# A change to a kernel

A Trainium2 kernel in Tile. Each change is traced through the code before it is run; then its result is given, and at the end why.

## The inputs

From the reference program:

~~~python
D_MODEL = 1024
BATCH = 1
SEQ = 2048
DEPTH = 1
HEAD_DIM = 64
N_HEADS = 8
N_KV_HEADS = 2
GROUP = N_HEADS // N_KV_HEADS
WINDOW = 128
BLOCK = 128
ATTN_SCALE = HEAD_DIM ** -0.5
ATTN_WIDTH = N_HEADS * HEAD_DIM
KV_WIDTH = N_KV_HEADS * HEAD_DIM
CONV_GROUPS = 8
CONV_WIDTH = CONV_GROUPS * 64
CONV_K = 3
IN_WIDTH = ATTN_WIDTH + 2 * KV_WIDTH + 3 * CONV_WIDTH + 2 * D_MODEL
D_FF = 2816
FFN_CONV_K = 3
NORM_EPS = 1e-5
kernel_name = "hybrid_swa_sink_shortconv_gated_convffn"
_drawn_inputs = setup_inputs
def setup_inputs(seed: int = 0) -> dict:
    key = jax.random.key(seed)
    ks = jax.random.split(key, 16)
    f32 = jnp.float32
    def nrm(k, shape, scale):
        return jax.random.normal(k, shape, f32) * scale
    return {
        "x": nrm(ks[0], (BATCH, SEQ, D_MODEL), 1.0),
        "mix_norm": 1.0 + nrm(ks[1], (DEPTH, D_MODEL), 0.02),
        "w_in": nrm(ks[2], (DEPTH, D_MODEL, IN_WIDTH), D_MODEL ** -0.5),
        "b_in": nrm(ks[3], (DEPTH, IN_WIDTH), 0.02),
        "sinks": nrm(ks[4], (DEPTH, N_HEADS), 0.5),
        "conv_w": nrm(ks[5], (DEPTH, CONV_K, CONV_WIDTH), CONV_K ** -0.5),
        "w_attn_branch": nrm(ks[6], (DEPTH, ATTN_WIDTH, D_MODEL), ATTN_WIDTH ** -0.5),
        "w_conv_branch": nrm(ks[7], (DEPTH, CONV_WIDTH, D_MODEL), CONV_WIDTH ** -0.5),
        "w_out": nrm(ks[8], (DEPTH, D_MODEL, D_MODEL), D_MODEL ** -0.5),
        "ffn_norm": 1.0 + nrm(ks[9], (DEPTH, D_MODEL), 0.02),
        "w_up": nrm(ks[10], (DEPTH, D_MODEL, 2 * D_FF), D_MODEL ** -0.5),
        "ffn_conv_w": nrm(ks[11], (DEPTH, FFN_CONV_K, 2 * D_FF), FFN_CONV_K ** -0.5),
        "w_down": nrm(ks[12], (DEPTH, D_FF, D_MODEL), D_FF ** -0.5),
        "final_norm": 1.0 + nrm(ks[13], (D_MODEL,), 0.02),
    }
def setup_inputs(seed=0):
    import zlib
    import numpy as np
    out = dict(_drawn_inputs(seed))
    spreads = {}
    factors = {'mix_norm': 2.742, 'sinks': 64.0, 'ffn_norm': 12.036, 'final_norm': 7.532, 'b_in': 3.412}
    for name, (base, spread) in spreads.items():
        noise = np.random.default_rng([zlib.crc32(name.encode()), seed]).standard_normal(out[name].shape)
        drawn = base * np.exp(spread * noise) if base else spread * noise
        out[name] = __import__('jax').numpy.asarray(drawn.astype(out[name].dtype))
    for name, factor in factors.items():
        out[name] = (out[name] * factor).astype(out[name].dtype)
    return out
~~~

## The kernel

This version passes the check below. Parts that the changes do not touch are left out, as marked.

~~~python
from contextlib import ExitStack
import concourse.bass as bass
import concourse.tile as tile
from concourse import mybir
from concourse._compat import with_exitstack
from concourse.masks import make_identity
F32 = mybir.dt.float32
F32R = mybir.dt.float32r
ALU = mybir.AluOpType
AF = mybir.ActivationFunctionType
AX = mybir.AxisListType
P = 128
S = 2048
D = 1024
T = 512
NCH = S // T
NT = T // P
KD = D // P
NH, HD, G = 8, 64, 4
DFF = 2816
NF = DFF // P
EPS = 1e-5
# ... lines 23 to 102 stand in the diff
    def tick():
        for e in list(later):
            e[0] -= 1
# ... lines 106 to 119 stand in the diff
        nc.tensor.matmul(ps, al, bh, start=False, stop=stop)
# ... lines 121 to 132 stand in the diff
            return ps
        t = tmp(f"r{name}")
        nc.vector.tensor_tensor(out=t, in0=ps, in1=rb, op=ALU.mult)
        return t
    def split(dh, dl, src):
        nc.scalar.copy(out=dh, in_=src)
        nc.vector.tensor_sub(out=dl, in0=src, in1=dh.bitcast(F32))
    def split_bias(dh, dl, src, b):
        nc.scalar.activation(out=dh, in_=src, func=AF.Identity, bias=b)
        nc.vector.scalar_tensor_tensor(out=dl, in0=src, scalar=b, in1=dh.bitcast(F32), op0=ALU.add, op1=ALU.subtract)
    def split_scale(dh, dl, src, g):
        nc.scalar.activation(out=dh, in_=src, func=AF.Copy, scale=g)
        nc.vector.scalar_tensor_tensor(out=dl, in0=src, scalar=g, in1=dh.bitcast(F32), op0=ALU.mult, op1=ALU.subtract)
    def square_sum(acc, src, k):
        if k == 0:
            nc.scalar.activation(out=acc, in_=src, func=AF.Square)
            return
# ... lines 150 to 157 stand in the diff
        parts = [acc, *more]
        for t in range(n):
            for i, a in enumerate(parts):
                nc.tensor.matmul(ps[:, t:t + 1], a[:, t * P:(t + 1) * P], ones, start=i == 0, stop=i == len(parts) - 1)
        ms = p_s.tile([P, NT], F32, name=f"ms{name}", tag="ms")
        r = p_s.tile([P, NT], F32, name=f"r{name}", tag="r")
        nc.vector.tensor_scalar(out=ms[:, :n], in0=ps[:, :n], scalar1=1.0 / D, scalar2=EPS, op0=ALU.mult, op1=ALU.add)
        nc.gpsimd.tensor_tensor(out=r[:, :n], in0=ms[:, :n], in1=nhalf[:, :n], op=ALU.pow)
        return r[:, :n]
    def rstd_row(r, name, copy=True):
        pb = psum(f"rb{name}")
        n = r.shape[-1]
        for t in range(n):
# ... lines 171 to 205 stand in the diff
        return st, xT
    def mixer_inputs(c, xT, st):
        if c:
            nc.scalar.copy(out=kT[:, :, 0:P], in_=kT[:, :, T:T + P].bitcast(F32))
            nc.scalar.copy(out=vt[:, 0, :, :], in_=vt[:, NT, :, :].bitcast(F32))
        q = p_16.tile([P, 2, 4, T], F32R, name=f"q{c}", tag="t16")
        vT = tmp(f"vT{c}")
        rb = None
        def take_k(ps):
            for kv in range(2):
                r = ROWS[kv]
                split_bias(kT[r, kv, P:], kT[r, 2 + kv, P:], ps[r, :], bc[r, I_K:I_K + 1])
                nc.scalar.copy(out=kT[ROWS[1 - kv], kv, P:], in_=kT[r, kv, P:].bitcast(F32))
        def take_v(ps):
            nc.scalar.activation(out=vT, in_=ps, func=AF.Identity, bias=bc[:, I_V:I_V + 1])
        def take_q(j, ps):
            for kv in range(2):
# ... lines 223 to 233 stand in the diff
            p0 = project(c, I_Q, xT, "q0_0")
            r = rstd_tokens(acc, "a0")
            p1 = project(c, I_Q + 1, xT, "q0_1")
            rb = rstd_row(r, "a0")
            take_k(scaled(pk, rb, "k0"))
            take_v(scaled(pv, rb, "v0"))
            take_q(0, scaled(p0, rb, "q0_0"))
            take_q(1, scaled(p1, rb, "q0_1"))
        else:
            take_k(project(c, I_K, xT, f"k{c}"))
            take_v(project(c, I_V, xT, f"v{c}"))
            for j in range(2):
                take_q(j, project(c, I_Q + j, xT, f"q{c}_{j}"))
        take_q(2, project(c, I_Q + 2, xT, f"q{c}_2", rb))
        pv = psum(f"vp{c}")
        for t in range(NT):
            nc.tensor.transpose(pv[:, t * P:(t + 1) * P], vT[:, t * P:(t + 1) * P], ident)
        split(vt[:, 1:, 0::3, :], vt[:, 1:, 1:3, :], pv.rearrange("p (t k d) -> p t k d", t=NT, k=2))
        take_q(3, project(c, I_Q + 3, xT, f"q{c}_3", rb))
        return q, rb
    def scores(c, q, b):
# ... lines 255 to 261 stand in the diff
            for kv in range(2):
                ps = psum(f"sc{c}_{b}_{hp}_{kv}").rearrange("p (h n) -> p h n", h=2)
                for h in range(2):
                    nc.tensor.matmul(ps[:, h, k0:], q[:, kv, hp * 2 + h, qs], kT[:, kv, keys], start=True, stop=False)
                    nc.tensor.matmul(ps[:, h, k0:], q[:, kv, hp * 2 + h, qs], kT[:, 2 + kv, keys], start=False, stop=True)
                nc.vector.scalar_tensor_tensor(out=ss[kv][:, hp * 2:hp * 2 + 2, k0:256], in0=ps[:, :, k0:],
                                               scalar=SCALE, in1=mask[:, None, k0:].to_broadcast([P, 2, 256 - k0]),
                                               op0=ALU.mult, op1=ALU.add)
        for kv in range(2):
            s = ss[kv]
            nm = f"{c}_{b}_{kv}"
            m = p_s.tile([P, G], F32, name=f"m{nm}", tag="m")
            den = p_s.tile([P, G], F32, name=f"den{nm}", tag="den")
            rden = p_s.tile([P, G], F32, name=f"rden{nm}", tag="rden")
            nc.vector.tensor_reduce(out=m, in_=s[:, :, k0:], axis=AX.X, op=ALU.max, negate=True)
            for g in range(G):
                nc.scalar.activation(out=s[:, g, k0:], in_=s[:, g, k0:], func=AF.Exp, bias=m[:, g:g + 1],
                                     accum_out=den[:, g:g + 1])
            nc.vector.reciprocal(out=rden, in_=den)
            nc.vector.tensor_tensor(out=s[:, :, k0:256], in0=s[:, :, k0:256],
                                    in1=rden[:, :, None].to_broadcast([P, G, 256 - k0]), op=ALU.mult)
        return ss
    def weights_to_keys(c, b, ss):
        pts = {}
        for kv in range(2):
            for kb in range(1 if c == 0 and b == 0 else 0, 2):
# ... lines 288 to 294 stand in the diff
    def attend(c, b, pts, attn):
        o = tmp(f"o{c}_{b}")
        for kv in range(2):
            po = psum(f"po{c}_{b}_{kv}")
            mms = [(vt[:, b + kb, 2 * kv:2 * kv + 2, :].rearrange("p a d -> p (a d)"), pt[:, i, :])
                   for (kv_, kb), pt in pts.items() if kv_ == kv for i in range(2)]
            for n, (v, p) in enumerate(mms):
                nc.tensor.matmul(po, v, p, start=n == 0, stop=n == len(mms) - 1)
            mine, other = ROWS[kv], ROWS[1 - kv]
            nc.scalar.copy(out=o[mine, :], in_=po[other, :])
            nc.vector.tensor_tensor(out=o[mine, :], in0=po[mine, :], in1=o[mine, :], op=ALU.add)
        bs = slice(b * P, (b + 1) * P)
        split(attn[:, 0, :, bs], attn[:, 1, :, bs], o.rearrange("p (g t) -> p g t", g=G))
    def conv_tiles(c, xT, rb, conv):
        for ct in range(4):
            ps = project(c, I_CC + ct, xT, f"cc{c}_{ct}", rb)
            cc = tmp(f"ccs{c}_{ct}")
            nc.scalar.activation(out=cc, in_=ps, func=AF.Identity, bias=bc[:, I_CC + ct:I_CC + ct + 1])
            yield
            ps = project(c, I_CX + ct, xT, f"cx{c}_{ct}", rb)
            u = tmp(f"u{c}_{ct}", T + 2)
            if c:
                nc.scalar.copy(out=u[:, 0:2], in_=uh[:, ct, :])
            else:
                nc.gpsimd.memset(u[:, 0:2], 0.0)
            nc.vector.scalar_tensor_tensor(out=u[:, 2:], in0=ps, scalar=bc[:, I_CX + ct:I_CX + ct + 1], in1=cc,
# ... lines 321 to 329 left out
            nc.vector.scalar_tensor_tensor(out=y, in0=ps, scalar=bc[:, I_CB + ct:I_CB + ct + 1], in1=y, op0=ALU.add,
                                           op1=ALU.mult)
            split(conv[:, 0, ct, :], conv[:, 1, ct, :], y)
            yield
    def gate(c, i, xT, rb):
        ps = project(c, i, xT, f"g{c}_{i}", rb)
        t = tmp(f"sg{c}_{i}")
        nc.scalar.activation(out=t, in_=ps, func=AF.Sigmoid, bias=bc[:, i:i + 1])
        return t
    def mixer(c, xT, st):
        q, rb = mixer_inputs(c, xT, st)
        attn = p_16.tile([P, 2, 4, T], F32R, name=f"attn{c}", tag="t16")
        conv = p_16.tile([P, 2, 4, T], F32R, name=f"conv{c}", tag="t16")
        fill = conv_tiles(c, xT, rb, conv)
        next(fill)
        ss = scores(c, q, 0)
        for _ in range(3):
            next(fill)
        for b in range(1, NT):
            nxt = scores(c, q, b)
            pts = weights_to_keys(c, b - 1, ss)
            next(fill)
            attend(c, b - 1, pts, attn)
            for _ in range(2 if b < NT - 1 else 1):
                next(fill)
            ss = nxt
        sa = gate(c, I_GA, xT, rb)
# ... lines 357 to 365 stand in the diff
            nsa = gate(c, I_GA + j + 1, xT, rb) if j < 7 else None
            product(pa, wt, range(4), pairs(attn, 4))
# ... lines 368 to 516 stand in the diff
            w_down, final_norm):
    import numpy as np
    f = {k: np.asarray(v) for k, v in locals().items() if k != "np"}
    def heads(a):
        return a.reshape((2, G, HD) + a.shape[1:]).swapaxes(0, 1).reshape(a.shape)
    def cols(a):
        return a.reshape(KD, P, -1, P).transpose(2, 1, 0, 3).reshape(-1, P, 1024)
    def down(g):
        a = f["w_down"][0][GROUPS[g][0] * P:(GROUPS[g][-1] + 1) * P]
        n = FG[g]
        return a.reshape(n, P, n, 8 // n, P).transpose(2, 1, 3, 0, 4).reshape(n, P, 1024)
    w_in0 = f["w_in"][0]
    w_in0 = np.concatenate([heads(w_in0[:, :512].T).T, w_in0[:, 512:]], axis=1)
    b_in0 = np.concatenate([heads(f["b_in"][0][:512]), f["b_in"][0][512:]])
    branch = np.concatenate([heads(f["w_attn_branch"][0]), f["w_conv_branch"][0]], axis=0)
    w = np.concatenate([cols(w_in0), cols(branch), cols(f["w_out"][0]), cols(f["w_up"][0])]
                       + [down(g) for g in range(len(FG))])
    return {
        "x": f["x"][0].reshape(NCH, T, KD, P).transpose(0, 2, 3, 1),
        "w": w,
        "bcol": b_in0.reshape(34, P).T,
        "g1": f["mix_norm"][0].reshape(KD, P).T,
        "g2": f["ffn_norm"][0].reshape(KD, P).T,
        "gf": f["final_norm"].reshape(KD, P).T,
        "cw": f["conv_w"][0].reshape(3, 4, P).transpose(2, 1, 0).reshape(P, 12),
        "fcw": f["ffn_conv_w"][0].reshape(3, 2 * NF, P).transpose(2, 1, 0).reshape(P, 6 * NF),
        "sinks": f["sinks"].reshape(1, NH),
    }
def kernel(**inputs):
# ... lines 546 to 553 left out
    for name in _INS:
        a = _np.ascontiguousarray(laid[name])
        arrays[f"in_{name}_dram"] = a
        args.append(nc.dram_tensor(f"in_{name}_dram", a.shape, _mybir.dt.from_np(a.dtype), kind="ExternalInput").ap())
    for i, (shape, dtype) in enumerate(_OUTS):
        dt = _mybir.dt.from_np(_np.dtype(dtype))
        args.append(nc.dram_tensor(f"out_{i}_dram", shape, dt, kind="ExternalOutput").ap())
# ... lines 561 to 564 left out
~~~

## The check

Each version is built for the chip and then run in the instruction-level simulator with its race detector on. The run must end, and the outputs must be finite and agree with the reference within bounds. A version can fail by a data race, a semaphore race, a deadlock, NaN or inf, wrong values, a read of memory that it has not written, or a refusal by the build. The simulator fills memory that was never written with NaN and refuses most reads of bytes that still belong to an earlier tile. Tile gives a tile its slot at its first write; tiles of one tag take their slots in the order in which the code first writes them, while other ready work may be reordered; a deadlock over slots is found when the kernel is built.

## Change 1, to the kernel above

~~~diff
--- before.py
+++ after.py
@@ -23,80 +23,102 @@
 SCALE = HD ** -0.5
 NEG = -1e30
 ROWS = [slice(0, HD), slice(HD, 2 * HD)]
-FG = [2, 4, 4, 4, 4, 4]
+FG = [4, 4, 4, 4, 4, 2]
 W_IN, W_BR, W_OUT, W_UP, W_DN = 0, 34, 42, 50, 94
 I_Q, I_K, I_V, I_CB, I_CC, I_CX, I_GA, I_GC = 0, 4, 5, 6, 10, 14, 18, 26
 GROUPS = [list(range(sum(FG[:i]), sum(FG[:i + 1]))) for i in range(len(FG))]
 def _dn_tiles(g):
     n = FG[g]
     return [W_DN + GROUPS[g][0] + i for i in range(n)], 8 // n
-def _ffn_steps():
-    steps = [("up", 0, f) for f in GROUPS[0]]
-    for g in range(len(GROUPS)):
-        nxt = GROUPS[g + 1] if g + 1 < len(GROUPS) else []
-        if nxt:
-            steps.append(("up", g + 1, nxt[0]))
-        steps.append(("down", g, None))
-        steps += [("up", g + 1, f) for f in nxt[1:]]
-    return steps
-FFN_STEPS = _ffn_steps()
-def _chunk_order():
+def _mixer_order():
     o = [I_K, I_V] + [I_Q + j for j in range(4)]
     for ct in range(4):
         o += [I_CC + ct, I_CX + ct, I_CB + ct]
     for j in range(8):
         o += [I_GA + j, I_GC + j, W_BR + j]
-    o += [W_OUT + i for i in range(8)]
-    for kind, g, f in FFN_STEPS:
-        o += [W_UP + f, W_UP + NF + f] if kind == "up" else _dn_tiles(g)[0]
+    return o + [W_OUT + i for i in range(8)]
+def _ffn_order():
+    o = []
+    for f in range(NF):
+        o.append(("A", f))
+        if f:
+            o.append(("S4", f - 1))
+        o += [("S21", f), ("S3", f)]
+    o.append(("S4", NF - 1))
+    for g in range(len(GROUPS)):
+        o += _dn_tiles(g)[0]
     return o
 @with_exitstack
 def layer_kernel(ctx: ExitStack, tc: tile.TileContext, x, w, bcol, g1, g2, gf, cw, fcw, sinks, out):
     nc = tc.nc
     const = ctx.enter_context(tc.tile_pool(name="const", bufs=1))
-    p_x = ctx.enter_context(tc.tile_pool(name="xT", bufs=1))
-    p_16 = ctx.enter_context(tc.tile_pool(name="t16", bufs=4))
-    p_wr = ctx.enter_context(tc.tile_pool(name="wr", bufs=2))
+    p_16 = ctx.enter_context(tc.tile_pool(name="t16", bufs=6))
     p_wh = ctx.enter_context(tc.tile_pool(name="wh", bufs=4))
-    p_4 = ctx.enter_context(tc.tile_pool(name="b4", bufs=8))
-    p_t = ctx.enter_context(tc.tile_pool(name="tmp", bufs=7))
-    p_r = ctx.enter_context(tc.tile_pool(name="rows", bufs=1))
     p_s = ctx.enter_context(tc.tile_pool(name="small", bufs=4))
     p_ps = ctx.enter_context(tc.tile_pool(name="ps", bufs=8, space=bass.MemoryType.PSUM))
+    p_d = ctx.enter_context(tc.tile_pool(name="dram", bufs=1, space=bass.MemoryType.DRAM))
+    pool = {}
     def psum(name):
         return p_ps.tile([P, 512], F32, name=name, tag="ps")
     def tmp(name, n=512):
-        return p_t.tile([P, n], F32, name=name, tag="tmp")
-    def load_stage(c):
-        st = p_16.tile([P, KD, T], F32, name=f"xst{c}", tag="t16")
-        for k in range(KD):
-            nc.sync.dma_start(out=st[:, k, :], in_=x[c, k])
-        return st
+        what = "tmp" if "tmp" in pool else "e"
+        return pool[what].tile([P, n], F32, name=name, tag=what)
+    def dram(name, shape, dt=F32):
+        return p_d.tile(shape, dt, name=name, tag=name)
     def load_const(ap, shape, name):
         t = const.tile(shape, F32, name=name)
         nc.sync.dma_start(out=t, in_=ap)
         return t
-    kT = const.tile([P, 4, P + T], F32R, name="kT")
-    vt = const.tile([P, NT + 1, 4, HD], F32R, name="vt")
-    uh = const.tile([P, 4, 2], F32, name="uh")
-    fh = const.tile([P, 2 * NF, 2], F32, name="fh")
-    fe = const.tile([P, 2 * NF, 2], F32, name="fe")
-    nc.gpsimd.memset(uh, 0.0)
-    nc.gpsimd.memset(kT[:, 2:, :].bitcast(F32), 0.0)
-    order = [(c, i) for c in range(NCH) for i in _chunk_order()]
+    h_d = [[dram(f"hd{c}_{k}", [P, T]) for k in range(KD)] for c in range(NCH)]
+    hn_d = [[dram(f"hnd{c}_{k}", [P, T]) for k in range(KD)] for c in range(NCH)]
+    up_d = [[dram(f"upd{d}_{i}", [P, 2, 4, T]) for i in range(7)] for d in range(2)]
+    act_d = [[[dram(f"actd{d}_{n}_{g}", [P, 2, FG[g], T]) for g in range(len(FG))] for n in range(2)]
+             for d in range(2)]
+    order = [(c, i) for c in range(NCH) for i in _mixer_order()] + [(NCH + d, i) for d in range(2) for i in _ffn_order()]
     ready = {}
+    pairs_raw = {}
     state = {"next": 0, "use": 0}
-    LOOK = 2
+    def raw_tile(name):
+        return pool["wr"].tile([P, 1024], F32, name=name, tag="wr")
     def fetch(parts=1):
         n = state["next"]
         state["next"] = n + 1
-        raw = p_wr.tile([P, 1024], F32, name=f"wr{n}", tag="wr")
         ready[n] = t = p_wh.tile([P, 2, 1024], F32R, name=f"wh{n}", tag="wh")
-        for i in range(parts):
-            cut = slice(i * 1024 // parts, (i + 1) * 1024 // parts)
-            nc.sync.dma_start(out=raw[:, cut], in_=w[order[n][1], :, cut])
+        where, i = order[n]
+        if isinstance(i, tuple):
+            yield fetch_sums(t, where, *i)
+            return
+        raw = raw_tile(f"wr{n}")
+        for p in range(parts):
+            cut = slice(p * 1024 // parts, (p + 1) * 1024 // parts)
+            nc.sync.dma_start(out=raw[:, cut], in_=w[i, :, cut])
             split(t[:, 0, cut], t[:, 1, cut], raw[:, cut])
             yield
+    def fetch_sums(t, where, kind, f):
+        lo, hi = slice(0, 512), slice(512, 1024)
+        nm = f"{where}_{f}"
+        if kind == "A":
+            r1, r2 = raw_tile(f"wra{nm}"), raw_tile(f"wrb{nm}")
+            pairs_raw[where, f] = [r1, r2]
+            nc.sync.dma_start(out=r1, in_=w[W_UP + f])
+            nc.sync.dma_start(out=r2, in_=w[W_UP + NF + f])
+            split(t[:, 0, :], t[:, 1, :], r1)
+        elif kind == "S21":
+            r1, r2 = pairs_raw[where, f]
+            s = raw_tile(f"ws{nm}")
+            pairs_raw[where, f].append(s)
+            nc.vector.tensor_tensor(out=s[:, hi], in0=r2[:, lo], in1=r2[:, hi], op=ALU.add)
+            nc.vector.tensor_tensor(out=s[:, lo], in0=s[:, hi], in1=r1[:, lo], op=ALU.add)
+            split(t[:, 0, :], t[:, 1, :], s)
+        elif kind == "S3":
+            r1, r2, s = pairs_raw[where, f]
+            s3 = pool["e"].tile([P, 512], F32, name=f"ws3{nm}", tag="e")
+            nc.vector.tensor_tensor(out=s3, in0=r1[:, lo], in1=r2[:, lo], op=ALU.add)
+            split(t[:, 0, lo], t[:, 1, lo], s3)
+            nc.vector.tensor_tensor(out=r2[:, lo], in0=s[:, lo], in1=r1[:, hi], op=ALU.add)
+        else:
+            r2 = pairs_raw.pop((where, f))[1]
+            split(t[:, 0, :], t[:, 1, :], r2)
     later = []
     def after(n, step):
         later.append([n, step])
@@ -106,14 +128,19 @@
             if e[0] < 0:
                 later.remove(e)
                 e[1]()
-    def weights(c, i):
+    def weights(c, i, look=None):
         tick()
         n = state["use"]
         assert order[n] == (c, i), (order[n], c, i)
         state["use"] = n + 1
-        while state["next"] <= min(n + LOOK, len(order) - 1):
+        look = look or (2 if c < NCH else 3)
+        while state["next"] <= min(n + look, len(order) - 1):
+            if order[state["next"]][0] >= NCH and "e" not in pool:
+                break
             list(fetch())
-        return ready.pop(n).rearrange("p s (k n) -> p s k n", k=KD)
+        return ready.pop(n)
+    def wtile(c, i, look=None):
+        return weights(c, i, look).rearrange("p s (k n) -> p s k n", k=KD)
     def mm3(ps, ah, al, bh, bl, start, stop):
         nc.tensor.matmul(ps, ah, bh, start=start, stop=False)
         nc.tensor.matmul(ps, ah, bl, start=False, stop=False)
@@ -121,12 +148,12 @@
     def product(ps, wt, ws, srcs):
         for n, (wi, src) in enumerate(zip(ws, srcs)):
             mm3(ps, wt[:, 0, wi, :], wt[:, 1, wi, :], src[0], src[1], n == 0, n == len(srcs) - 1)
-    def pairs(t, n):
+    def pairs(t, n=4):
         return [(t[:, 0, k, :], t[:, 1, k, :]) for k in range(n)]
     def project(c, i, xT, name, rb=None):
-        wt = weights(c, i)
+        wt = wtile(c, i)
         ps = psum(name)
-        product(ps, wt, range(KD), pairs(xT, KD))
+        product(ps, wt, range(KD), [x for t in xT for x in pairs(t)])
         return scaled(ps, rb, name)
     def scaled(ps, rb, name):
         if rb is None:
@@ -150,8 +177,10 @@
         sq = tmp("sq")[:, :src.shape[-1]]
         nc.scalar.activation(out=sq, in_=src, func=AF.Square)
         nc.vector.tensor_tensor(out=acc, in0=acc, in1=sq, op=ALU.add)
+    def row_tile(name, tag, bufs=1):
+        return pool["rows"].tile([P, T], F32, name=name, tag=tag, bufs=bufs if "tmp" in pool else 1)
     def new_acc(name):
-        return p_r.tile([P, T], F32, name=name, tag="acc")
+        return row_tile(name, "acc")
     def rstd_tokens(acc, name, more=()):
         ps = psum(f"ss{name}")
         n = acc.shape[-1] // P
@@ -171,35 +200,42 @@
             nc.tensor.transpose(pb[:, t * P:(t + 1) * P], r[:, t:t + 1].to_broadcast([P, P]), ident)
         if not copy:
             return pb[:, :n * P]
-        rb = p_r.tile([P, T], F32, name=f"rbs{name}", tag="rb", bufs=2)
+        rb = row_tile(f"rbs{name}", "rb", 2)
         nc.scalar.copy(out=rb[:, :n * P], in_=pb[:, :n * P])
         return rb[:, :n * P]
     def rstd_later(acc, name, use, n=1):
         after(n, lambda: (lambda r: after(1, lambda: use(rstd_row(r, name))))(rstd_tokens(acc, name)))
-    def norm1_scale(c, st):
+    def norm1_sums(c):
         acc = new_acc(f"acca{c}")
         for k in range(KD):
-            square_sum(acc, st[:, k, :], k)
-        def scale(rb):
-            for k in range(KD):
-                nc.vector.scalar_tensor_tensor(out=st[:, k, :], in0=st[:, k, :], scalar=g1c[:, k:k + 1], in1=rb,
-                                               op0=ALU.mult, op1=ALU.mult)
-        rstd_later(acc, f"a{c}", scale)
-    def norm1_split(c, st):
-        xT = p_x.tile([P, 2, KD, T], F32R, name=f"xnT{c}", tag="xT")
+            t = tmp(f"xs{c}_{k}")
+            nc.sync.dma_start(out=t, in_=x[c, k])
+            square_sum(acc, t, k)
+            yield
+        rows = {}
+        rstd_later(acc, f"a{c}", lambda rb: rows.update(rb=rb))
+        yield rows
+    def norm1_split(c, rows):
+        xT = x_tiles(c)
         for k in range(KD):
-            split(xT[:, 0, k, :], xT[:, 1, k, :], st[:, k, :])
-        return xT
+            t = tmp(f"xn{c}_{k}")
+            nc.sync.dma_start(out=t, in_=x[c, k])
+            nc.vector.scalar_tensor_tensor(out=t, in0=t, scalar=g1c[:, k:k + 1], in1=rows["rb"], op0=ALU.mult,
+                                           op1=ALU.mult)
+            split(xT[k // 4][:, 0, k % 4, :], xT[k // 4][:, 1, k % 4, :], t)
+            yield xT
+    def x_tiles(c):
+        return [p_16.tile([P, 2, 4, T], F32R, name=f"xnT{c}_{i}", tag="t16") for i in range(2)]
     def first_loads():
         st = p_16.tile([P, KD, T], F32, name="xst0", tag="t16")
-        xT = p_x.tile([P, 2, KD, T], F32R, name="xnT0", tag="xT")
+        xT = x_tiles(0)
         fetches = [fetch(4), fetch(4)]
         for k in range(KD):
             if k % 2 == 0:
                 for f in fetches:
                     next(f)
             nc.sync.dma_start(out=st[:, k, :], in_=x[0, k])
-            split_scale(xT[:, 0, k, :], xT[:, 1, k, :], st[:, k, :], g1c[:, k:k + 1])
+            split_scale(xT[k // 4][:, 0, k % 4, :], xT[k // 4][:, 1, k % 4, :], st[:, k, :], g1c[:, k:k + 1])
         for f in fetches:
             list(f)
         list(fetch())
@@ -223,11 +259,11 @@
                 r = ROWS[kv]
                 split_bias(q[r, kv, j, :], q[ROWS[1 - kv], kv, j, :], ps[r, :], bc[r, I_Q + j:I_Q + j + 1])
         if c == 0:
-            wk, wv = weights(c, I_K), weights(c, I_V)
+            wk, wv = wtile(c, I_K), wtile(c, I_V)
             pk, pv = psum("k0"), psum("v0")
             for k in range(KD):
                 for wt, ps in ((wk, pk), (wv, pv)):
-                    mm3(ps, wt[:, 0, k, :], wt[:, 1, k, :], xT[:, 0, k, :], xT[:, 1, k, :], k == 0, k == KD - 1)
+                    mm3(ps, wt[:, 0, k, :], wt[:, 1, k, :], *pairs(xT[k // 4])[k % 4], k == 0, k == KD - 1)
             acc = new_acc("acca0")
             for k in range(KD):
                 square_sum(acc, st[:, k, :], k)
@@ -255,7 +291,7 @@
         k0 = P if c == 0 and b == 0 else 0
         keys = slice(b * P + k0, b * P + 256)
         qs = slice(b * P, (b + 1) * P)
-        ss = [p_4.tile([P, G, 257], F32, name=f"s{c}_{b}_{kv}", tag="b4") for kv in range(2)]
+        ss = [pool["b4"].tile([P, G, 257], F32, name=f"s{c}_{b}_{kv}", tag="b4") for kv in range(2)]
         for kv in range(2):
             nc.scalar.copy(out=ss[kv][:, :, 256], in_=sinkb[:, kv * G:(kv + 1) * G])
         for hp in range(2):
@@ -288,7 +324,7 @@
                 ps = psum(f"pt{c}_{b}_{kv}_{kb}")
                 for g in range(G):
                     nc.tensor.transpose(ps[:, g * P:(g + 1) * P], ss[kv][:, g, kb * P:(kb + 1) * P], ident)
-                pt = p_4.tile([P, 2, T], F32R, name=f"pts{c}_{b}_{kv}_{kb}", tag="b4")
+                pt = pool["b4"].tile([P, 2, T], F32R, name=f"pts{c}_{b}_{kv}_{kb}", tag="b4")
                 split(pt[:, 0, :], pt[:, 1, :], ps)
                 pts[kv, kb] = pt
         return pts
@@ -357,9 +393,11 @@
         pts = weights_to_keys(c, NT - 1, ss)
         sc = gate(c, I_GC, xT, rb)
         attend(c, NT - 1, pts, attn)
+        filler = fillers(c)
         merged = [p_16.tile([P, 2, 4, T], F32R, name=f"mg{c}_{i}", tag="t16") for i in range(2)]
         for j in range(8):
-            wt = weights(c, W_BR + j)
+            wt = wtile(c, W_BR + j)
+            next(filler, None)
             pc, pa = psum(f"brc{c}_{j}"), psum(f"bra{c}_{j}")
             product(pc, wt, range(4, 8), pairs(conv, 4))
             nc.vector.tensor_tensor(out=sc, in0=pc, in1=sc, op=ALU.mult)
@@ -368,149 +406,266 @@
             nc.vector.tensor_tensor(out=sa, in0=pa, in1=sa, op=ALU.mult)
             nc.vector.tensor_tensor(out=sa, in0=sa, in1=sc, op=ALU.add)
             split(merged[j // 4][:, 0, j % 4, :], merged[j // 4][:, 1, j % 4, :], sa)
+            next(filler, None)
             if j < 7:
                 sa, sc = nsa, gate(c, I_GC + j + 1, xT, rb)
         return merged
+    def fillers(c):
+        sums = norm1_sums(c + 1) if c + 1 < NCH else iter(())
+        ups = up_operands(0, (c - 2) * 2, (c - 1) * 2) if c >= 2 else iter(())
+        for i in range(16):
+            if i < 9:
+                rows = next(sums, None)
+                if rows is not None:
+                    next_rows[c + 1] = rows
+            next(ups, None)
+            yield
+        for _ in ups:
+            pass
     def load_h(c):
         hs = []
         for k in range(0, KD, 2):
-            t = p_4.tile([P, 2, T], F32, name=f"h{c}_{k}", tag="b4")
+            t = pool["b4"].tile([P, 2, T], F32, name=f"h{c}_{k}", tag="b4")
             for i in range(2):
                 nc.sync.dma_start(out=t[:, i, :], in_=x[c, k + i])
                 hs.append(t[:, i, :])
         return hs
     def out_proj(c, merged, hs):
-        hT = p_x.tile([P, 2, KD, T], F32R, name=f"hnT{c}", tag="xT")
         acc = new_acc(f"accb{c}")
+        fill = norm1_split(c + 1, next_rows.pop(c + 1)) if c + 1 < NCH else iter(())
+        xT = None
         for j in range(KD):
-            wt = weights(c, W_OUT + j)
+            wt = wtile(c, W_OUT + j)
             ps = psum(f"wo{c}_{j}")
-            product(ps, wt, range(KD), pairs(merged[0], 4) + pairs(merged[1], 4))
+            product(ps, wt, range(KD), pairs(merged[0]) + pairs(merged[1]))
             nc.vector.tensor_tensor(out=hs[j], in0=ps, in1=hs[j], op=ALU.add)
-            split_scale(hT[:, 0, j, :], hT[:, 1, j, :], hs[j], g2c[:, j:j + 1])
+            nc.sync.dma_start(out=h_d[c][j], in_=hs[j])
             square_sum(acc, hs[j], j)
-        return hT, acc
-    def ffn_edges():
-        w3 = fcwc.rearrange("p (f k) -> p f k", k=3)
-        t = p_s.tile([P, 2 * NF], F32, name="fet", tag="fet", bufs=1)
-        nc.vector.tensor_tensor(out=fe[:, :, 0], in0=fh[:, :, 1], in1=w3[:, :, 1], op=ALU.mult)
-        nc.vector.tensor_tensor(out=t, in0=fh[:, :, 0], in1=w3[:, :, 0], op=ALU.mult)
-        nc.vector.tensor_tensor(out=fe[:, :, 0], in0=fe[:, :, 0], in1=t, op=ALU.add)
-        nc.vector.tensor_tensor(out=fe[:, :, 1], in0=fh[:, :, 1], in1=w3[:, :, 0], op=ALU.mult)
-    def ffn_tap(c, ft, u):
-        w3 = [fcwc[:, ft * 3 + k:ft * 3 + k + 1] for k in range(3)]
-        a = tmp(f"a{c}_{ft}")
-        nc.scalar.activation(out=a, in_=u, func=AF.Copy, scale=w3[2])
-        nc.scalar.copy(out=fh[:, ft, :], in_=u[:, T - 2:])
-        nc.vector.scalar_tensor_tensor(out=a[:, 1:], in0=u[:, :T - 1], scalar=w3[1], in1=a[:, 1:], op0=ALU.mult,
-                                       op1=ALU.add)
-        nc.vector.scalar_tensor_tensor(out=a[:, 2:], in0=u[:, :T - 2], scalar=w3[0], in1=a[:, 2:], op0=ALU.mult,
-                                       op1=ALU.add)
-        if c:
-            nc.vector.tensor_tensor(out=a[:, 0:2], in0=a[:, 0:2], in1=fe[:, ft, :], op=ALU.add)
-        return a
-    def ffn(c, hT, acc, hs):
-        if c:
-            ffn_edges()
-        acts, st, xT, rb, facc = {}, None, None, None, None
+            xT = next(fill, None)
+        def norm2(rb):
+            for k in range(KD):
+                nc.vector.scalar_tensor_tensor(out=hs[k], in0=hs[k], scalar=g2c[:, k:k + 1], in1=rb, op0=ALU.mult,
+                                               op1=ALU.mult)
+                nc.sync.dma_start(out=hn_d[c][k], in_=hs[k])
+        if c + 1 < NCH:
+            rstd_later(acc, f"b{c}", norm2)
+        else:
+            norm2(rstd_row(rstd_tokens(acc, f"b{c}"), f"b{c}"))
+        return xT
+    def up_operands(d, first, last):
+        big = "b4" if "b4" in pool else "u"
+        def get(name, tag, dt=F32):
+            return pool[tag].tile([P, 2, T], dt, name=f"{name}{d}_{k}", tag=tag)
+        def out(src, places):
+            n = len(places)
+            hi, lo = (get(f"uo{s}{places[0]}_", big if big == "b4" else "a", F32R)[:, :n, :] for s in "hl")
+            split(hi, lo, src)
+            for i, place in enumerate(places):
+                nc.sync.dma_start(out=up_d[d][place][:, 0, k, :], in_=hi[:, i, :].bitcast(F32))
+                nc.sync.dma_start(out=up_d[d][place][:, 1, k, :], in_=lo[:, i, :].bitcast(F32))
+        for k in range(first, last):
+            b1, b2 = get("ub1_", big), get("ub2_", big)
+            for t, i, n, kk in ((b1, 0, 0, k), (b1, 1, 1, k + 4), (b2, 0, 1, k), (b2, 1, 0, k + 4)):
+                nc.sync.dma_start(out=t[:, i, :], in_=hn_d[2 * d + n][kk])
+            yield
+            t13 = get("ut_", big)
+            nc.vector.tensor_tensor(out=t13, in0=b1, in1=b2[:, 0:1, :].to_broadcast([P, 2, T]), op=ALU.subtract)
+            out(b2[:, 1:2, :], [1])
+            yield
+            nc.vector.scalar_tensor_tensor(out=b2[:, 0, :], in0=b1[:, 1, :], scalar=-1.0, in1=t13[:, 0, :], op0=ALU.mult,
+                                           op1=ALU.subtract)
+            nc.vector.scalar_tensor_tensor(out=b2[:, 1, :], in0=b2[:, 0, :], scalar=-1.0, in1=b2[:, 1, :], op0=ALU.mult,
+                                           op1=ALU.subtract)
+            out(b1, [0, 5])
+            yield
+            out(t13, [3, 4])
+            yield
+            out(b2, [2, 6])
+            yield
+    def load_up(d):
+        ts = []
+        for i in range(7):
+            p = p_16 if i < 6 else pool["x7"]
+            t = p.tile([P, 2, 4, T], F32R, name=f"upx{d}_{i}", tag="t16" if i < 6 else "x7")
+            nc.sync.dma_start(out=t.bitcast(F32), in_=up_d[d][i])
+            ts.append(t)
+        return ts
+    def up(d):
+        c = NCH + d
+        xs = load_up(d)
+        n1, n2 = slice(2, T + 2), slice(T + 2, 2 * T + 2)
+        def mms(bank, wt, half, xi, start, stop):
+            ws = wt[:, :, half * 512:(half + 1) * 512].rearrange("p s (k n) -> p s k n", k=4)
+            for k in range(4):
+                ah, al = ws[:, 0, k, :], ws[:, 1, k, :]
+                bh, bl = xs[xi][:, 0, k, :], xs[xi][:, 1, k, :]
+                nc.tensor.matmul(bank, ah, bh, start=start and k == 0, stop=False, skip_group_check=True)
+                nc.tensor.matmul(bank, ah, bl, start=False, stop=False, skip_group_check=True)
+                nc.tensor.matmul(bank, al, bh, start=False, stop=stop and k == 3, skip_group_check=True)
+        def new_u(f, what):
+            ft = f + (NF if what == "v" else 0)
+            u = pool["u"].tile([P, 2 * T + 2], F32, name=f"u{what}{d}_{f}", tag="u")
+            if d == 0:
+                nc.gpsimd.memset(u[:, 0:2], 0.0)
+            else:
+                nc.scalar.copy(out=u[:, 0:2], in_=fh[:, ft, :])
+            return u
+        def taps(u, f, what):
+            ft = f + (NF if what == "v" else 0)
+            if d == 0:
+                nc.scalar.copy(out=fh[:, ft, :], in_=u[:, 2 * T:])
+            a = pool["a"].tile([P, 2 * T], F32, name=f"a{what}{d}_{f}", tag="a")
+            w3 = [fcwc[:, ft * 3 + k:ft * 3 + k + 1] for k in range(3)]
+            nc.scalar.activation(out=a, in_=u[:, 2:], func=AF.Copy, scale=w3[2])
+            for k in (1, 0):
+                nc.vector.scalar_tensor_tensor(out=a, in0=u[:, k:k + 2 * T], scalar=w3[k], in1=a, op0=ALU.mult,
+                                               op1=ALU.add)
+            return a
+        def finish(p, s4):
+            f = p["f"]
+            mms(p["z"], s4, 0, 5, False, True)
+            nc.vector.tensor_tensor(out=p["g"][:, n2], in0=p["z"], in1=p["g"][:, n2], op=ALU.add)
+            mms(p["x"], s4, 1, 6, False, True)
+            nc.scalar.copy(out=p["v"][:, n1], in_=p["x"])
+            ag = taps(p["g"], f, "g")
+            nc.scalar.activation(out=ag, in_=ag, func=AF.Silu)
+            av = taps(p["v"], f, "v")
+            nc.vector.tensor_tensor(out=av, in0=ag, in1=av, op=ALU.mult)
+            g = next(i for i, fs in enumerate(GROUPS) if f in fs)
+            i = f - GROUPS[g][0]
+            for n in range(2):
+                hi, lo = (pool["e"].tile([P, T], F32R, name=f"ac{s}{d}_{f}_{n}", tag="e") for s in "hl")
+                split(hi, lo, av[:, n * T:(n + 1) * T])
+                nc.sync.dma_start(out=act_d[d][n][g][:, 0, i, :], in_=hi.bitcast(F32))
+                nc.sync.dma_start(out=act_d[d][n][g][:, 1, i, :], in_=lo.bitcast(F32))
+        prev = None
+        for f in range(NF):
+            x_, y_, z_ = (psum(f"up{b}{d}_{f}") for b in "xyz")
+            p = {"f": f, "x": x_, "z": z_, "g": new_u(f, "g")}
+            wt = weights(c, ("A", f))
+            mms(x_, wt, 0, 0, True, False)
+            nc.scalar.copy(out=p["g"][:, n1], in_=x_)
+            mms(y_, wt, 1, 1, True, True)
+            nc.vector.tensor_tensor(out=p["g"][:, n1], in0=y_, in1=p["g"][:, n1], op=ALU.add)
+            if prev:
+                finish(prev, weights(c, ("S4", f - 1)))
+            wt = weights(c, ("S21", f))
+            mms(x_, wt, 0, 2, False, False)
+            nc.scalar.copy(out=p["g"][:, n2], in_=x_)
+            mms(z_, wt, 1, 3, True, False)
+            p["v"] = new_u(f, "v")
+            mms(x_, weights(c, ("S3", f)), 0, 4, False, False)
+            nc.scalar.copy(out=p["v"][:, n2], in_=x_)
+            nc.vector.tensor_tensor(out=p["v"][:, n2], in0=z_, in1=p["v"][:, n2], op=ALU.add)
+            prev = p
+        finish(prev, weights(c, ("S4", NF - 1)))
+    def down(d):
+        c = NCH + d
+        hs = []
+        for n in range(2):
+            t = p_16.tile([P, KD, T], F32, name=f"hr{d}_{n}", tag="t16")
+            for k in range(KD):
+                nc.sync.dma_start(out=t[:, k, :], in_=h_d[2 * d + n][k])
+            hs.append([t[:, k, :] for k in range(KD)])
+        fill = up_operands(1, 0, 4) if d == 0 else iter(())
+        def load_act(g):
+            ts = []
+            for n in range(2):
+                t = p_16.tile([P, 2, FG[g], T], F32R, name=f"act{d}_{n}_{g}", tag="t16")
+                nc.sync.dma_start(out=t.bitcast(F32), in_=act_d[d][n][g])
+                ts.append(t)
+            return ts
+        def one(g, acts, wt, per, j, n, accs):
+            k = FG[g]
+            ps = psum(f"dn{d}_{g}_{j}_{n}")
+            product(ps, wt, range(j % per * k, (j % per + 1) * k), pairs(acts[n], k))
+            nc.vector.tensor_tensor(out=hs[n][j], in0=ps, in1=hs[n][j], op=ALU.add)
+            if accs:
+                square_sum(accs[n], hs[n][j], j)
         last = len(GROUPS) - 1
-        for kind, g, f in FFN_STEPS:
-            if kind == "up":
-                if f == GROUPS[g][0]:
-                    if g == last and c + 1 < NCH:
-                        st = load_stage(c + 1)
-                    acts[g] = p_16.tile([P, 2, 4, T], F32R, name=f"act{c}_{g}", tag="t16")
-                if g == last and f == GROUPS[g][1] and c + 1 < NCH:
-                    norm1_scale(c + 1, st)
-                i = f - GROUPS[g][0]
-                pg = project(c, W_UP + f, hT, f"up{c}_{f}")
-                r = rstd_tokens(acc, f"b{c}") if rb is None else None
-                pu = project(c, W_UP + NF + f, hT, f"up{c}_{NF + f}")
-                if rb is None:
-                    rb = rstd_row(r, f"b{c}")
-                ga = ffn_tap(c, f, scaled(pg, rb, f"ug{c}_{f}"))
-                nc.scalar.activation(out=ga, in_=ga, func=AF.Silu)
-                va = ffn_tap(c, NF + f, scaled(pu, rb, f"uv{c}_{f}"))
-                nc.vector.tensor_tensor(out=va, in0=ga, in1=va, op=ALU.mult)
-                split(acts[g][:, 0, i, :], acts[g][:, 1, i, :], va)
+        nxt = load_act(0)
+        for g in range(len(GROUPS)):
+            acts = nxt
+            if g < last:
+                nxt = load_act(g + 1)
+            tiles, per = _dn_tiles(g)
+            if g < last:
+                for ti, i in enumerate(tiles):
+                    wt = wtile(c, i)
+                    for j in range(ti * per, (ti + 1) * per):
+                        for n in range(2):
+                            one(g, acts, wt, per, j, n, None)
+                    next(fill, None)
                 continue
-            act, n = acts.pop(g), FG[g]
-            tiles, per = _dn_tiles(g)
-            if g == last and c == NCH - 1:
-                down_last(c, act, [weights(c, wi) for wi in tiles], per, hs)
-                continue
-            if g == last:
-                xT = norm1_split(c + 1, st)
-                facc = new_acc(f"accf{c}")
-            srcs = pairs(act, n)
-            at_once = 2 if g == last else 1
-            for t0 in range(0, len(tiles), at_once):
-                outs = []
-                for ti in range(t0, t0 + at_once):
-                    wt = weights(c, tiles[ti])
-                    outs += [(ti * per + jj, jj, wt, psum(f"dn{c}_{g}_{ti * per + jj}")) for jj in range(per)]
-                for ks in ((range(n - 1), (n - 1,)) if g == last else (range(n),)):
-                    for j, jj, wt, ps in outs:
-                        for k in ks:
-                            mm3(ps, wt[:, 0, jj * n + k, :], wt[:, 1, jj * n + k, :], *srcs[k], k == 0, k == n - 1)
-                for j, jj, wt, ps in outs:
-                    nc.vector.tensor_tensor(out=hs[j], in0=ps, in1=hs[j], op=ALU.add)
-                    if g == last:
-                        square_sum(facc, hs[j], j)
-        if facc is not None:
-            rstd_later(facc, f"f{c}", lambda rb: store(c, hs, rb, slice(0, T)), 2)
-        return xT
-    def down_last(c, act, wts, per, hs):
-        n, H = 8 // per, T // 2
-        for half in range(2):
-            ts = slice(half * H, (half + 1) * H)
-            acc = new_acc(f"accf{c}_{half}")[:, :H]
-            for j in range(KD):
-                tick()
-                ps = psum(f"dl{half}_{j}")[:, :H]
-                product(ps, wts[j // per], range(j % per * n, (j % per + 1) * n), [(a[:, ts], e[:, ts]) for a, e in
-                                                                               pairs(act, n)])
-                nc.vector.tensor_tensor(out=hs[j][:, ts], in0=ps, in1=hs[j][:, ts], op=ALU.add)
-                if j < KD - 1 or half == 0:
-                    square_sum(acc, hs[j][:, ts], j)
-            if half == 0:
-                rstd_later(acc, f"f{c}_0", lambda rb, ts=ts: store(c, hs, rb, ts))
-        sq = tmp("sq")[:, :H]
-        nc.scalar.activation(out=sq, in_=hs[-1][:, ts], func=AF.Square)
-        store(c, hs, rstd_row(rstd_tokens(acc, f"f{c}_1", [sq]), f"f{c}_1", copy=False), ts)
+            for _ in fill:
+                pass
+            accs = [new_acc(f"accf{d}_{n}") for n in range(2)]
+            wts = [wtile(c, i, 2) for i in tiles]
+            for n in range(2):
+                for j in range(KD):
+                    if n:
+                        tick()
+                    one(g, acts, wts[j // per], per, j, n, accs)
+                if n == 0:
+                    rstd_later(accs[0], f"f{d}_0", lambda rb: store(2 * d, hs[0], rb, slice(0, T)))
+            if d == 0:
+                rstd_later(accs[1], f"f{d}_1", lambda rb: store(2 * d + 1, hs[1], rb, slice(0, T)))
+            else:
+                store(2 * d + 1, hs[1], rstd_row(rstd_tokens(accs[1], f"f{d}_1"), f"f{d}_1", copy=False), slice(0, T))
     def store(c, hs, rb, ts):
         for k in range(KD):
-            o = tmp(f"out{c}_{k}")[:, :ts.stop - ts.start]
+            o = pool["e"].tile([P, T], F32, name=f"out{c}_{k}", tag="e")
             nc.vector.scalar_tensor_tensor(out=o, in0=hs[k][:, ts], scalar=gfc[:, k:k + 1], in1=rb, op0=ALU.mult,
                                            op1=ALU.mult)
             nc.sync.dma_start(out=out[c, k, :, ts], in_=o)
+    next_rows = {}
+    fh = const.tile([P, 2 * NF, 2], F32, name="fh")
     g1c = load_const(g1, [P, KD], "g1c")
-    stage, xT = first_loads()
-    bc = load_const(bcol, [P, 34], "bc")
-    g2c = load_const(g2, [P, KD], "g2c")
-    gfc = load_const(gf, [P, KD], "gfc")
-    cwc = load_const(cw, [P, 12], "cwc")
-    fcwc = load_const(fcw, [P, 3 * 2 * NF], "fcwc")
-    sinkb = load_const(sinks.to_broadcast([P, NH]), [P, NH], "sinkb")
-    ident = const.tile([P, P], F32, name="ident")
-    make_identity(nc, ident)
-    ones = const.tile([P, 1], F32, name="ones")
-    nc.gpsimd.memset(ones, 1.0)
-    nhalf = const.tile([P, NT], F32, name="nhalf")
-    nc.gpsimd.memset(nhalf, -0.5)
-    mask = const.tile([P, 256], F32, name="mask")
-    nc.gpsimd.memset(mask, 0.0)
-    nc.gpsimd.affine_select(out=mask, in_=mask, pattern=[[-1, 256]], compare_op=ALU.is_ge, fill=NEG, base=128,
-                            channel_multiplier=1)
-    nc.gpsimd.affine_select(out=mask, in_=mask, pattern=[[1, 256]], compare_op=ALU.is_gt, fill=NEG, base=0,
-                            channel_multiplier=-1)
-    for c in range(NCH):
-        merged = mixer(c, xT, stage)
-        hs = load_h(c)
-        hT, acc = out_proj(c, merged, hs)
-        xT = ffn(c, hT, acc, hs)
-    while later:
-        tick()
+    with ExitStack() as mix:
+        def mpool(name, bufs):
+            return mix.enter_context(tc.tile_pool(name=name, bufs=bufs))
+        cm = mpool("cm", 1)
+        pool.update(wr=mpool("wr", 2), b4=mpool("b4", 8), tmp=mpool("tmp", 7), rows=mpool("rows", 1))
+        kT = cm.tile([P, 4, P + T], F32R, name="kT")
+        vt = cm.tile([P, NT + 1, 4, HD], F32R, name="vt")
+        uh = cm.tile([P, 4, 2], F32, name="uh")
+        nc.gpsimd.memset(uh, 0.0)
+        nc.gpsimd.memset(kT[:, 2:, :].bitcast(F32), 0.0)
+        stage, xT = first_loads()
+        bc = load_const(bcol, [P, 34], "bc")
+        g2c = load_const(g2, [P, KD], "g2c")
+        gfc = load_const(gf, [P, KD], "gfc")
+        cwc = load_const(cw, [P, 12], "cwc")
+        fcwc = load_const(fcw, [P, 3 * 2 * NF], "fcwc")
+        sinkb = load_const(sinks.to_broadcast([P, NH]), [P, NH], "sinkb")
+        nc.scalar.activation(out=fcwc[:, 3 * NF:], in_=fcwc[:, 3 * NF:], func=AF.Copy, scale=-1.0)
+        ident = const.tile([P, P], F32, name="ident")
+        make_identity(nc, ident)
+        ones = const.tile([P, 1], F32, name="ones")
+        nc.gpsimd.memset(ones, 1.0)
+        nhalf = const.tile([P, NT], F32, name="nhalf")
+        nc.gpsimd.memset(nhalf, -0.5)
+        mask = cm.tile([P, 256], F32, name="mask")
+        nc.gpsimd.memset(mask, 0.0)
+        nc.gpsimd.affine_select(out=mask, in_=mask, pattern=[[-1, 256]], compare_op=ALU.is_ge, fill=NEG, base=128,
+                                channel_multiplier=1)
+        nc.gpsimd.affine_select(out=mask, in_=mask, pattern=[[1, 256]], compare_op=ALU.is_gt, fill=NEG, base=0,
+                                channel_multiplier=-1)
+        for c in range(NCH):
+            merged = mixer(c, xT, stage)
+            hs = load_h(c)
+            xT = out_proj(c, merged, hs)
+        pool.clear()
+    with ExitStack() as ffn:
+        def fpool(name, bufs):
+            return ffn.enter_context(tc.tile_pool(name=name, bufs=bufs, reuse_waits="tile"))
+        pool.update(x7=fpool("x7", 1), wr=fpool("wrf", 4), e=fpool("e", 4), u=fpool("u", 3), a=fpool("a", 2),
+                    rows=fpool("rowsf", 1))
+        for d in range(2):
+            up(d)
+            down(d)
+        while later:
+            tick()
 _INS = ["x", "w", "bcol", "g1", "g2", "gf", "cw", "fcw", "sinks"]
 _OUTS = [((NCH, KD, P, T), "float32")]
 def _layout(x, mix_norm, w_in, b_in, sinks, conv_w, w_attn_branch, w_conv_branch, w_out, ffn_norm, w_up, ffn_conv_w,
~~~

### Trace

1. Hunks in order.
- `FG` becomes [4,4,4,4,4,2]; `_dn_tiles` and `_layout.down` follow it.
- `order` becomes 4 mixer chunks, then two FFN passes with steps A, S4, S21, S3.
- Pools: `t16` 6 bufs, DRAM pool, `pool` dict; DRAM tiles `h_d`, `hn_d`, `up_d`, `act_d`.
- `fetch`/`fetch_sums`: weight sums in tags `wr`, `e`, `wh`.
- `weights`: look 3 in the FFN, break while `"e"` is missing.
- `xT` becomes two `t16` tiles; `norm1_sums`/`norm1_split` become generators.
- `scores`, `weights_to_keys`, `load_h` use `pool["b4"]`.
- `fillers`, `up_operands`: operands through `b4`, or `u` and `a`.
- `out_proj`: delayed `norm2` into `hn_d`.
- `up`, `down`, `store`: 7-product scheme, PSUM `x_`, `y_`, `z_`.
- Main: mixer pools close, FFN pools open; value taps negated.

2. Algebra. Let a,b be K-halves of chunk n0, c,d of chunk n1; G1,G2,V1,V2 the weight halves. Operands: 0=a, 1=b, 3=a-c, 4=d-c, 5=d, 2=-d-a+c, 6=-(place 2)-b = d+a-c-b. Weights: S21 lo = V1+V2+G1, hi = V1+V2; S3 = G1+V1; S4 lo = V1+V2+G1+G2, hi = V2.
- g(n0) = G1a+G2b.
- x2 = G1a+(V1+V2+G1)(c-a-d); z = (V1+V2)(a-c)+(V1+V2+G1+G2)d; sum = G1c+G2d, correct.
- x3 = x2+(G1+V1)(d-c) = -(V1+V2)a+V2c-V2d; plus z1 gives -V1c-V2d.
- x4 = x3+V2(d+a-c-b) = -V1a-V2b.
Both values are negated, and `scale=-1.0` on `fcwc[:, 3 * NF:]` undoes it; `fh` carries the same sign.

3. PSUM. `x_` opens with `start=True` once; later `mms` add. The Trainium skill, "PSUM — Partial Sum Buffer", states that a synchronised read inside a group is allowed and that a start clears bits only in its own bank; each tile is one bank. Live at once: previous `x`, `z`, new `x`, `y`: 4 of 8.

4. SBUF per partition, mixer: t16 6×16 = 96 KiB, wh 32, wr 8, b4 8×4128 B ≈ 32.3, tmp 7×2080 ≈ 14.2, rows 6, cm ≈ 16, const ≈ 1.8, small under 1: ≈ 207. The old version held 64+32 KiB for t16 and xT, with the same other pools, so the total is unchanged in bytes. FFN: 96+32+16 (x7)+16 (wrf)+8 (e)+12384 B (u)+8 (a)+4 (rows, bufs 1) ≈ 192 KiB, with const and small on top. Both fit.

5. Deferred steps. `after(n)` fires on tick n+1. `norm1_sums`: step i=8 runs at j=4 after `wtile`; ticks at gate GA5 and gate GC5 fire `rstd_tokens`, `wtile` j=5 and gate GA6 fire `rstd_row`. `rows["rb"]` exists before `out_proj`. `norm2(c)` fires at tick 4 of `mixer(c+1)`, well before `fillers(c+1)`. `fillers(2)` (k 0..1) reads `hn_d[0]`, `hn_d[1]`, both written by then; `fillers(3)` covers k 2..3. Each has 10 yields in 16 steps. `acc` bufs 1: `acca` is read out before `accb` is written.

6. t16 in the mixer: at the branch loop xT×2, attn, conv, merged×2 = 6, q already released. In `out_proj`: merged×2 plus the new xT×2. `b4`: `hs` of chunk c−1 are freed by `norm2`; `up_operands` holds b1, b2, t13, hi, lo = 5 of 8 while `load_h` comes later. No cycle.

7. `wr` (4 slots) with look 3. The pair (f) holds r1, r2, s. r1 and s are last read in S3(f); r2 in S4(f). Fetch order: A(f+1), S4(f), S21(f+1). At A(f+1): r2(f) live, plus two new = 3; s(f+1) after S4(f) = 3. The releasing instructions precede in code and need only `wh` and `e` slots. `wh`: tiles n..n+3 = 4; the write of n+3 needs n−1 released, whose matmuls are earlier. In `wts = [wtile(c, i, 2) ...]` two tiles are held: second call at n+1 fetches to n+3, giving n..n+3 = 4. It fits exactly. S3 leaves the high half of its tile unwritten; `mms(..., 0, 4, ...)` reads half 0 only.

8. Pool `u` (3) in `up`: g(f), v(f), g(f+1) = 3; `finish(prev)` frees two before v(f+1). `a` (2): ag, av. `up_operands(1)` inside `down(0)`: b1, b2, t13 fill `u`; hi, lo fill `a` and are freed by their DMAs. b1(k+1) waits for b1(k), released after `out(b1, ...)`. It has 20 yields; `down` gives 20 `next(fill)`, then drains.

9. t16 in `down(0)`: hs×2, acts×2, nxt×2 = 6. `load_act(g+1)` needs acts(g−1) freed, by earlier matmuls. At `up(1)`, `load_up` needs 6 t16 slots for xs0..xs5. `hs[0]` is stored within `down(0)` (8 ticks at n=1). `hs[1]` is stored by `rstd_later(accs[1], ...)`, emitted at tick 4 of `up(1)`: ticks are A0, S21(0), S3(0), A1. So `hs[1]` holds a slot until then and xs5 has to wait. Before A1's tick the matmuls use xs 0,1,2,3,4; xs5 is first read in `finish(prev)` after A1. The chain to the store: `rstd_tokens` at tick 2, `rstd_row` and `store` at tick 4, none needing xs5. The waiting DMA of xs5 is written in code ahead of sync DMAs (xs6, weight loads, stores), but Tile grants slots while scheduling and may reorder other ready work of other tags; no later t16 write is needed before the release. No cycle.

10. `acc` in the FFN: `row_tile` gives bufs 1 once `"tmp"` is gone, and `accs` holds two tiles. accs[1] is first written at n=1, j=0 by `square_sum`; accs[0] is released by `rstd_tokens`, emitted at the tick of j=1 (second tick). Does this close a cycle? The Square into accs[1] waits for the slot. `rstd_tokens(accs[0])` needs accs[0] complete, `ones`, and a PSUM slot. PSUM tiles of tag `ps` before it: dn(n=1, j=0), freed by the vector add into `hs[1][0]`, independent of accs[1]. So the matmuls run, the slot frees, and the Square follows. The old `down_last` had this shape, but the closing fact is that independence. `e` (4): `sq` tiles of j≥1 wait on accs[1] only, which is granted.

11. `tmp` after `pool.clear()`: nothing is pending in `later` at that point, since c=3 calls `norm2` directly and `fillers(3)` has no sums. Closures `store` use `pool["e"]` while the FFN stack is open; the last store is direct.

12. New operands. DMAs bitcast F32R to F32 on both sides, so no cast on the sync queue. The last `store` for d=1 reads `rb` from PSUM with one PSUM input. `tensor_tensor(in0=z_, in1=p["v"])` has one PSUM input. DRAM round trips go through pool tiles, which Tile orders; `act_d` shape [P,2,FG[g],T] is fully written by f over all 22 tiles and both n. Whether the builder accepts a DMA-written F32R matmul operand via bitcast, `reuse_waits`, or `skip_group_check` is not checked here.

13. Precision. Sums are formed in fp32 before hi/lo splitting; cancellation costs a few fp32 roundings on operands of like size.

14. Weighing. No certain fault is found. The riskiest access is the xs5 load in `up(1)`, waiting on `hs[1]`; it is closed by `rstd_later(accs[1], ...)` firing at A1's tick, before `mms(p["z"], s4, 0, 5, ...)`. Next come the single `acc` slot and builder acceptance. The forecast is a pass, with a slot deadlock or refusal as the likeliest alternatives.

Verdict before the run: it passes the check (chance of passing: 62 in 100).

### Result

The version passed the check. It also gave the right result on a Trainium2 chip.

## Why change 1 passed

A near version deadlocked:

~~~text
DeadlockException: Deadlock detected!
Tile rbsf0_1_14360 (needed by I-14361, InstTensorCopy from kernel.py::206) is waiting for a slot of tag 'u' of pool 'u' (bufs=3); all of that tag's slots are held by ug1_0_14256, ug1_1_14353, uv1_0_14328.
Tile upx1_5_14249 (needed by I-14250, InstDMACopy from kernel.py::492) is waiting for a slot of tag 't16' of pool 't16' (bufs=6); all of that tag's slots are held by hr0_1_12598, upx1_0_14239, upx1_1_14241, upx1_2_14243, upx1_3_14245, upx1_4_14247.
[cut]
~~~

From that version to this one:

~~~diff
--- before.py
+++ after.py
@@ -129,10 +129,10 @@
                 later.remove(e)
                 e[1]()
-    def weights(c, i):
+    def weights(c, i, look=None):
         tick()
         n = state["use"]
         assert order[n] == (c, i), (order[n], c, i)
         state["use"] = n + 1
-        look = 2 if c < NCH - 1 or (c == NCH - 1 and n + 3 < NCH * len(_mixer_order())) else 3
+        look = look or (2 if c < NCH else 3)
         while state["next"] <= min(n + look, len(order) - 1):
             if order[state["next"]][0] >= NCH and "e" not in pool:
@@ -140,6 +140,6 @@
             list(fetch())
         return ready.pop(n)
-    def wtile(c, i):
-        return weights(c, i).rearrange("p s (k n) -> p s k n", k=KD)
+    def wtile(c, i, look=None):
+        return weights(c, i, look).rearrange("p s (k n) -> p s k n", k=KD)
     def mm3(ps, ah, al, bh, bl, start, stop):
         nc.tensor.matmul(ps, ah, bh, start=start, stop=False)
@@ -179,7 +179,5 @@
         nc.vector.tensor_tensor(out=acc, in0=acc, in1=sq, op=ALU.add)
     def row_tile(name, tag, bufs=1):
-        if "rows" in pool:
-            return pool["rows"].tile([P, T], F32, name=name, tag=tag, bufs=bufs)
-        return pool["u"].tile([P, 2 * T + 2], F32, name=name, tag="u")[:, :T]
+        return pool["rows"].tile([P, T], F32, name=name, tag=tag, bufs=bufs if "tmp" in pool else 1)
     def new_acc(name):
         return row_tile(name, "acc")
@@ -603,5 +601,5 @@
                 pass
             accs = [new_acc(f"accf{d}_{n}") for n in range(2)]
-            wts = [wtile(c, i) for i in tiles]
+            wts = [wtile(c, i, 2) for i in tiles]
             for n in range(2):
                 for j in range(KD):
@@ -662,5 +660,6 @@
         def fpool(name, bufs):
             return ffn.enter_context(tc.tile_pool(name=name, bufs=bufs, reuse_waits="tile"))
-        pool.update(x7=fpool("x7", 1), wr=fpool("wrf", 4), e=fpool("e", 4), u=fpool("u", 3), a=fpool("a", 2))
+        pool.update(x7=fpool("x7", 1), wr=fpool("wrf", 4), e=fpool("e", 4), u=fpool("u", 3), a=fpool("a", 2),
+                    rows=fpool("rowsf", 1))
         for d in range(2):
             up(d)
~~~

The easiest break is the hand-over from `down(0)` to `up(1)`. `load_up` asks for six `t16` slots while `hs[1]` (`hr0_1`) still holds one, so `upx1_5` waits until `store` has read `hs[1]`. That store needs `rbsf0_1`, which `rstd_later(accs[1], ...)` emits at the fourth tick of `up(1)`, in `weights(c, ("A", 1))`. By then `new_u` has taken g(0), v(0) and g(1), all three `u` slots.

In the near version `row_tile` fell back to `pool["u"].tile(..., tag="u")`. The message shows two edges of the cycle: `rbsf0_1` waits for `u`, held by `ug1_0`, `ug1_1`, `uv1_0`, and `upx1_5` waits for `t16`, held by `hr0_1` and `upx1_0` to `upx1_4`. The code gives the rest: g(0) and v(0) are released in `finish`, which begins with `mms(p["z"], s4, 0, 5, False, True)` and so needs `upx1_5`; g(1) is released later still.

The deciding rule comes from the code and the message: a tile on the path that frees a slot must not need a tag all of whose slots are held by tiles that wait for that slot. `rows=fpool("rowsf", 1)`, with `row_tile` always using `pool["rows"]`, gives `rb` its own tag. `load_up`, `new_u` and `finish` stand unchanged in both versions. Such a slot deadlock is found while building, so that version gave no program.

The trace in hindsight. Step 9 decided it: it found `xs5` waiting on `hs[1]` and timed `store` before `finish`, but never checked which tag `rbs` takes, the line that matters; step 8 counted `u` as full without linking it.
Step 4: "the total is unchanged in bytes" is false; `t16` plus `xT` stays 96 KiB, but `fe` (44×2×4 = 352 B) and `fet` (44×4 = 176 B) are gone.
Step 8: "`down` gives 20 `next(fill)`" is true: 5 groups × 4 tiles.
Step 5's tick counts are true: the ticks fall in the printed branch loop of `mixer` and in `mixer_inputs`. The result settles step 12's doubts on `reuse_waits`, `skip_group_check` and the bitcast loads, and step 13's precision, on the chip too.

To carry over. When a delayed step frees a slot that a later phase is already waiting for, list the tag of every tile that step allocates, and check that none is filled by tiles released only after the waiting tile arrives.
